# A change to a kernel

A Trainium2 kernel in raw Bass. Each change is traced through the code before it is run; then its result is given, and at the end why.

## The inputs

From the reference program:

~~~python
D_MODEL = 1024
BATCH = 1
SEQ = 256
DEPTH = 2
CONV_WIDTH = D_MODEL // 2
CONV_GROUPS = 8
CONV_KERNEL = 31
N_HEADS = 8
HEAD_DIM = 64
N_KV_HEADS = 2
GQA = N_HEADS // N_KV_HEADS
ATTN_WIDTH = N_HEADS * HEAD_DIM
KV_WIDTH = N_KV_HEADS * HEAD_DIM
MIX_WIDTH = CONV_WIDTH + ATTN_WIDTH
N_BRANCH = 3
IN_WIDTH = 2 * CONV_WIDTH + ATTN_WIDTH + 6 * KV_WIDTH + N_HEADS * N_BRANCH
CMP_BLOCK = 32
CMP_STRIDE = 16
CMP_HIDDEN = 256
SEL_BLOCK = 64
SEL_TOPK = 8
WINDOW = 512
Q_BLOCK = 128
FORCE_BONUS = 1e4
NEG_INF = -1e30
D_FF = 2816
N_EXPERTS = 8
TOP_K = 2
D_FF_EXPERT = 3584
N_DENSE = (DEPTH + 1) // 2
N_MOE = DEPTH // 2
EPS = 1e-6
kernel_name = "hymba_conformer_nsa_moe_block"
_drawn_inputs = setup_inputs
def setup_inputs(seed: int = 0) -> dict:
    key = jax.random.key(seed)
    ks = jax.random.split(key, 32)
    def nrm(k, shape, scale):
        return jax.random.normal(k, shape, jnp.float32) * scale
    L, Dh = DEPTH, HEAD_DIM
    return {
        "x": nrm(ks[0], (BATCH, SEQ, D_MODEL), 1.0),
        "attn_norm_g": 1.0 + nrm(ks[1], (L, D_MODEL), 0.02),
        "w_in": nrm(ks[2], (L, D_MODEL, IN_WIDTH), D_MODEL ** -0.5),
        "conv_dw_w": nrm(ks[3], (L, CONV_KERNEL, CONV_WIDTH), CONV_KERNEL ** -0.5),
        "conv_dw_b": nrm(ks[4], (L, CONV_WIDTH), 0.02),
        "conv_ln_g": 1.0 + nrm(ks[5], (L, CONV_WIDTH), 0.02),
        "conv_ln_b": nrm(ks[6], (L, CONV_WIDTH), 0.02),
        "q_norm_g": 1.0 + nrm(ks[7], (L, Dh), 0.02),
        "k_norm_g": 1.0 + nrm(ks[8], (L, N_BRANCH, Dh), 0.02),
        "cmp_pos_k": nrm(ks[9], (L, CMP_BLOCK, Dh), 0.1),
        "cmp_pos_v": nrm(ks[10], (L, CMP_BLOCK, Dh), 0.1),
        "cmp_k_w1": nrm(ks[11], (L, CMP_BLOCK * Dh, CMP_HIDDEN), (CMP_BLOCK * Dh) ** -0.5),
        "cmp_k_b1": nrm(ks[12], (L, CMP_HIDDEN), 0.02),
        "cmp_k_w2": nrm(ks[13], (L, CMP_HIDDEN, Dh), CMP_HIDDEN ** -0.5),
        "cmp_k_b2": nrm(ks[14], (L, Dh), 0.02),
        "cmp_v_w1": nrm(ks[15], (L, CMP_BLOCK * Dh, CMP_HIDDEN), (CMP_BLOCK * Dh) ** -0.5),
        "cmp_v_b1": nrm(ks[16], (L, CMP_HIDDEN), 0.02),
        "cmp_v_w2": nrm(ks[17], (L, CMP_HIDDEN, Dh), CMP_HIDDEN ** -0.5),
        "cmp_v_b2": nrm(ks[18], (L, Dh), 0.02),
        "w_out": nrm(ks[19], (L, MIX_WIDTH, D_MODEL), MIX_WIDTH ** -0.5),
        "ffn_norm_g": 1.0 + nrm(ks[20], (L, D_MODEL), 0.02),
        "dense_w1": nrm(ks[21], (N_DENSE, D_MODEL, D_FF), D_MODEL ** -0.5),
        "dense_w3": nrm(ks[22], (N_DENSE, D_MODEL, D_FF), D_MODEL ** -0.5),
        "dense_w2": nrm(ks[23], (N_DENSE, D_FF, D_MODEL), D_FF ** -0.5),
        "router_w": nrm(ks[24], (N_MOE, D_MODEL, N_EXPERTS), D_MODEL ** -0.5),
        "moe_w1": nrm(ks[25], (N_MOE, N_EXPERTS, D_MODEL, D_FF_EXPERT), D_MODEL ** -0.5),
        "moe_w3": nrm(ks[26], (N_MOE, N_EXPERTS, D_MODEL, D_FF_EXPERT), D_MODEL ** -0.5),
        "moe_w2": nrm(ks[27], (N_MOE, N_EXPERTS, D_FF_EXPERT, D_MODEL), D_FF_EXPERT ** -0.5),
    }
def setup_inputs(seed=0):
    import zlib
    import numpy as np
    out = dict(_drawn_inputs(seed))
    spreads = {}
    factors = {'q_norm_g': 2.689,
     'k_norm_g': 4.149,
     'cmp_pos_k': 3.113,
     'cmp_k_b1': 8.0,
     'cmp_k_b2': 6.557,
     'cmp_v_b1': 2.822,
     'cmp_v_b2': 3.737}
    for name, (base, spread) in spreads.items():
        noise = np.random.default_rng([zlib.crc32(name.encode()), seed]).standard_normal(out[name].shape)
        drawn = base * np.exp(spread * noise) if base else spread * noise
        out[name] = __import__('jax').numpy.asarray(drawn.astype(out[name].dtype))
    for name, factor in factors.items():
        out[name] = (out[name] * factor).astype(out[name].dtype)
    return out
~~~

## The kernel

This version passes the check below. Parts that the changes do not touch are left out, as marked.

~~~python
from contextlib import ExitStack
import concourse.bass as bass
from concourse import mybir
P = 128
BANK = 512
ALU = mybir.AluOpType
ACT = mybir.ActivationFunctionType
F32 = mybir.dt.float32
F32R = mybir.dt.float32r
I32 = mybir.dt.int32
AX_X = mybir.AxisListType.X
NEG = -1e30
EPS = 1e-6
def hymba_trunk(nc, x, w_in, cmp_k_w1, cmp_v_w1, w_out, dense_w1, dense_w3, dense_w2,
                moe_w1, moe_w3, moe_w2, small, rows, router, out):
    S, D = x.shape
    L = w_in.shape[0]
    CONV = w_out.shape[1] // 2
    HD, KV, G = 64, 2, 4
# ... lines 20 to 22 left out
    NCMP = (S - CMP_BLOCK) // CMP_STRIDE + 1
    CPAD = 32
    MC = CPAD + NCMP
    HID = cmp_k_w1.shape[2]
# ... lines 27 to 29 left out
    KD = D // P
    NH = D // BANK
# ... lines 32 to 37 left out
    FCH = FE // BANK
# ... lines 39 to 42 left out
    col, at = {}, 0
# ... lines 44 to 48 left out
    SLOTS, SLOT, PIECE, RAW, SPLIT = 4, 8 * BANK, 4 * BANK, 7, 3
    DG = 2 * P
    NDG = FD // DG
# ... lines 52 to 63 left out
    slot_of = {key: n for n, key in enumerate(slots)}
    halved = [key for key in slots if key[0] == "win" and key[2] < 2]
    turn_of = {key: len([o for o in slots[:n + 1] if o not in halved and slot_of[o] % SLOTS == n % SLOTS])
               for n, key in enumerate(slots)}
    piece_of = {key: n for n, key in enumerate(pieces)}
    BASE = len(pieces)
# ... lines 70 to 76 stand in the diff
    HALF, QUARTER = P // 2, P // 4
    SHARED = tuple(((2, n * QUARTER, QUARTER, 0), (n, HALF, QUARTER, QUARTER), (n, 0, QUARTER, HALF),
                    (n, QUARTER, QUARTER, HALF + QUARTER)) for n in range(2))
    MIXED = (((0, 0, P, 0),), ((1, 0, HALF, 0), (2, 0, HALF, HALF)))
    PAIRED = (((0, 0, HALF, 0), (1, 0, HALF, HALF)),)
    WHOLE = (((0, 0, P, 0),), ((0, P, P, 0),))
# ... lines 83 to 129 stand in the diff
            at.append(at[-1] + n)
        return at, again
    PARTS = tally([len(order) for order in FETCH], len(FETCH_AGAIN))
    USES = tally([len(uses(lanes)) for lanes in LANES], len(uses(WHOLE)))
    STEPS = tally([FCH * len(lanes) for lanes in LANES], FCH * len(WHOLE))
    OWN, FOUR = tally([len(lanes) for lanes in LANES], len(WHOLE)), tally([4] * TURNS, 4)
    COPIED = tally([2 * len(lanes) for lanes in LANES], 2 * len(WHOLE))
    SUMS = tally([2 * BLOCKS * len(lanes) for lanes in LANES], 2 * BLOCKS * len(WHOLE))
    SELECTS = tally([NT * sum(len(readers(lane)) for lane in lanes) for lanes in LANES], NT * len(WHOLE))
    def places():
        free, got, filled = list(FIRST_PARTS), [], [0] * RING
        until = {}
        for t, lanes in enumerate(LANES):
            last = last_uses(lanes)
            for what in FETCH[t]:
                if free:
                    s, after = free.pop(0), None
# ... lines 147 to 149 left out
                until[s] = USES[0][t] + last[what]
                filled[s] += 1
# ... lines 152 to 157 stand in the diff
            return ctx.enter_context(nc.sbuf_tensor(name, shape, dt))
        def sem(name):
# ... lines 160 to 162 left out
        assert SHIFT * 4 == 64
# ... lines 164 to 173 left out
        ident = sb("ident", [P, P])
        before = sb("before", [P, P])
# ... lines 176 to 213 left out
        def carve(sizes):
            at, got = 0, []
# ... lines 216 to 252 left out
        hn_flat = hn[:].rearrange("p i d -> p (i d)")
# ... lines 254 to 261 left out
        cpT = sq_[:, 0:NT * BANK].rearrange("p (i n) -> p i n", i=NT)
# ... lines 263 to 265 left out
        hT_hi, hT_lo = sb_d("hT_hi", [P, KD, S], F32R), sb_d("hT_lo", [P, KD, S], F32R)
        dact_hi, dact_lo = sb_d("dact_hi", [P, 2, 2, S], F32R), sb_d("dact_lo", [P, 2, 2, S], F32R)
        dsg, dact = sb_d("dsg", [P, 2, 2 * S]), sb_d("dact", [P, 2, 2 * S])
        dense_phase.close()
# ... lines 270 to 277 stand in the diff
        selT = sb_e("selT", [P, 2, S])
        slot_weight = sb_e("slot_weight", [P, 2])
        key, rank, room, extra = sb_e("key", [P, E]), sb_e("rank", [P, E]), sb_e("room", [P, E]), sb_e("extra", [P, E])
        above, perm = sb_e("above", [P, E, E]), sb_e("perm", [P, E, E])
        moved = sb_e("moved", [P, NT, E, E])
# ... lines 283 to 289 stand in the diff
        glu_arrived = [sem(f"glu{h}_arrived") for h in range(2)]
        slot_arrived = [sem(f"slot{s}_arrived") for s in range(SLOTS)]
        piece_arrived = [sem(f"piece{s}_arrived") for s in range(RAW)]
        part_arrived = [sem(f"part{s}_arrived") for s in range(RING)]
# ... lines 294 to 323 left out
        w_hi_ready, w_lo_ready, w_used = sem("w_hi_ready"), sem("w_lo_ready"), sem("w_used")
# ... lines 325 to 333 left out
        sg_ready, act_ready = sem("sg_ready"), sem("act_ready")
        actT_psum, actT_ready = sem("actT_psum"), sem("actT_ready")
        sel_ready, own_psum, own_ready = sem("sel_ready"), sem("own_psum"), sem("own_ready")
        xs_psum, xs_ready = sem("xs_psum"), sem("xs_ready")
        down_psum, summed, back_psum, added = sem("down_psum"), sem("summed"), sem("back_psum"), sem("added")
# ... lines 339 to 366 left out
        def last_read(key):
            kind, l, c = key
# ... lines 369 to 373 left out
        def wait_slot(eng, kind, l, c):
            n = slot_of[kind, l, c]
            eng.wait_ge(slot_arrived[n % SLOTS], 16 * turn_of[kind, l, c])
        def wait_raw(eng, t):
            eng.wait_ge(piece_arrived[t % RAW], 16 * (t // RAW + 1))
        def part(s):
            if s < 2 * SLOTS:
                home, at = ring, s
            elif s < 2 * SLOTS + 2 * SPLIT:
                home, at = scratch, s - 2 * SLOTS
            else:
                home, at = ring_more, s - 2 * SLOTS - 2 * SPLIT
            return home[:, at * PIECE:(at + 1) * PIECE]
        def nth(j, counts, n):
            at, again = counts
            return at[j] + n if isinstance(j, int) else j * again + (at[TURNS] + n)
        def used(j, lanes, key):
            return nth(j, USES, BASE + uses(lanes).index(key) + 1)
        def step(lanes, c, n, sub=0):
# ... lines 393 to 404 stand in the diff
            if isinstance(j, int):
                s, turn, _ = PLACE[PARTS[0][j] + PART[j][key]]
# ... lines 407 to 413 stand in the diff
            return slice(n * P + tile[3], n * P + tile[3] + tile[2])
        units = [(0, 0, 0, 4), (0, 1, 0, 4), (1, 0, 0, 2), (1, 0, 2, 2), (1, 1, 0, 2), (1, 1, 2, 2)]
# ... lines 416 to 422 left out
        GLU_BANK = (0, 6, 7, 5)
        Z_COUNT, Z_BANK = ((5, 6), (1, 2), (3, 4)), ((0, 5), (2, 1), (4, 3))
        MEAN_BANK, VAR_BANK, DEV_BANK = (0, 1), (4, 6), (3, 1)
        ZDUP_BANK, HID_BANK, KC_BANK, CS_BANK = (6, 7), 2, 6, 7
        Q_BANK, K_BANK, CPT_BANK, O_BANK = (4, 0), (1, 3), (4, 6), (3, 0)
        Q_TURN, K_TURN, CONV_COUNT = (2, 4), (1, 3), (94, 124)
        S_BANK = ((7, 5), (4, 2), (1, 3), (6, 5), (2, 0), (1, 7))
        PT_BANK = ((0, 7), (4, 5), (4, 6), (5, 6), (5, 6), (0, 7))
# ... lines 431 to 437 stand in the diff
        def _(sp):
            for i in range(NT):
                sp.dma_start(x_sb[:, i, :], x[i * P:(i + 1) * P, :]).then_inc(x_loaded[i], 16)
            tenant = {}
            for key in stream:
                if key in slot_of:
                    n = slot_of[key]
                    parts, dst, arrived = (2 * (n % SLOTS), 2 * (n % SLOTS) + 1), slot(n), slot_arrived[n % SLOTS]
                else:
                    t = piece_of[key]
                    parts, dst, arrived = (place(t),), raw(t), piece_arrived[t % RAW]
                for before_it in dict.fromkeys(tenant[q] for q in parts if q in tenant):
                    sp.wait_ge(*last_read(before_it))
                tenant.update({q: key for q in parts})
                src, k, m = source(*key)
                dst = dst[:, 0:k * m].rearrange("p (k n) -> p k n", k=k)
                if key in halved:
                    sp.dma_start(dst[:, :, 0:S], src[:, :, 0:S]).then_inc(glu_arrived[0], 16)
                    if key[2] == 1:
                        for c in range(2):
                            sp.dma_start(view("win", key[1], c)[:, :, S:BANK],
                                         source("win", key[1], c)[0][:, :, S:BANK]).then_inc(glu_arrived[1], 16)
                else:
                    sp.dma_start(dst, src).then_inc(arrived, 16)
# ... lines 462 to 464 left out
            def fetch(w, s, kind, c, at):
                w1, w3, w2 = w
                if kind == "e2":
                    f = CHUNK[c] * FB + 2 * at
# ... lines 469 to 477 stand in the diff
                for m, (kind, c, half, who) in enumerate(FETCH[t], PARTS[0][t]):
                    s, _, after = PLACE[m]
                    if after is not None:
                        sp.wait_ge(w_used, BASE + after)
                    elif s in tenant:
                        sp.wait_ge(*last_read(tenant[s]))
                    elif s < 2 * SLOTS + 2 * SPLIT:
                        sp.wait_ge(o_psum, NT * L)
                    else:
                        sp.wait_ge(*last_read(("wout", L - 1, NH - 1)))
                    if who not in w:
                        if RANKS[t][who] == 0:
                            w[who] = weights(0)
                        else:
                            sp.wait_ge(order_ready, 1)
# ... lines 493 to 495 left out
            sp.wait_ge(trips_ready, 1)
            more = sp.value_load(trips_i[0:1, 0:1], min_val=0, max_val=1)
            with sp.If(more > 0):
                freed = [last_uses(WHOLE)[key] for key in FETCH_AGAIN]
                sp.wait_ge(w_used, BASE + USES[0][TURNS])
                with sp.Fori(0, E) as j:
                    w = weights(j)
                    for m, (kind, c, half, _) in enumerate(FETCH_AGAIN):
# ... lines 504 to 510 stand in the diff
                n, i = divmod(q, NT)
                sp.wait_ge(added, FOUR[0][TURNS - 1] + q + 1)
                sp.dma_start(out[i * P:(i + 1) * P, n * BANK:(n + 1) * BANK],
                             x_sb[:, i, n * BANK:(n + 1) * BANK]).then_inc(stored, 16)
            sp.wait_ge(stored, 16 * NT * NH)
        @block.gpsimd
        def _(pl):
            nc.gpsimd.memset(ident[:], 0.0).then_inc(const_step, 1)
# ... lines 519 to 534 left out
            nc.gpsimd.memset(tie[:, 0:1], float(16 * S * E)).then_inc(tie_ready, 1)
# ... lines 536 to 553 left out
            for l in range(L):
# ... lines 555 to 559 left out
                def squares(h):
                    pl.wait_ge(centred_ready, 2 * l + h + 1)
                    part = slice(2 * h, 2 * h + 2)
# ... lines 563 to 609 left out
        def _(sc):
# ... lines 611 to 635 left out
            for l in range(L):
# ... lines 637 to 812 left out
                if l == 0:
                    for g in range(NDG + 1):
                        if g >= 1:
                            sc.wait_ge(dact_ready, g)
                            if g >= 3:
                                sc.wait_ge(w_used, piece_of["d2", 0, g - 3] + 1)
# ... lines 819 to 821 left out
                        if g < NDG:
                            sc.wait_ge(w_used, piece_of["d1", 0, g] + 1)
# ... lines 824 to 829 left out
            for q in range(4):
                i, h = divmod(q, 2)
                sc.wait_ge(hback_psum, q + 1)
                nc.scalar.copy(h_rows[:, i, h * BANK:(h + 1) * BANK], bank[HBACK_BANK[q]][:]).then_inc(h_ready, 1)
            sc.wait_ge(lse_ready, 1)
            nc.scalar.activation(rv[:, 3, :], rv[:, 2, :], ACT.Exp).then_inc(lexp_ready, 1)
            nc.scalar.activation(cstat[:, 1:2], ones[:, 0:1], ACT.Silu)
            def gathered(j, lanes, q):
# ... lines 838 to 877 stand in the diff
                turn(t, LANES[t], LANES[t + 1] if t + 1 < TURNS else None)
            sc.wait_ge(trips_ready, 1)
            more = sc.value_load(trips_i[0:1, 0:1], min_val=0, max_val=1)
            with sc.If(more > 0):
                with sc.Fori(0, E) as j:
                    nc.scalar.activation(cstat[:, 1:2], ones[:, 0:1], ACT.Silu)
                    for q in range(4):
                        gathered(j, WHOLE, q)
                    turn(j, WHOLE)
        @block.vector
        def _(dv):
# ... lines 889 to 905 left out
            def normalise(m):
# ... lines 907 to 911 left out
                if m > 0:
                    dv.wait_ge(w_used, BASE)
# ... lines 914 to 933 left out
            def add_to_x(b, i, n):
                part = x_sb[:, i, n * BANK:(n + 1) * BANK]
# ... lines 936 to 1275 left out
            def chosen_slots(slots, numbers, column):
                for i in range(NT):
                    V.tensor_scalar(sel[:, i, slots], numbers, pos_tab[:, i, bass.ds(column, 1)], None,
                                    ALU.is_equal).then_inc(sel_ready, 1)
# ... lines 1280 to 1291 left out
            def select_again(j):
                dv.wait_ge(own_psum, nth(j, OWN, 0))
# ... lines 1294 to 1314 left out
            link(V.tensor_reduce(mcount[:, 0:1], order_f[:], AX_X, ALU.max))
            link(V.tensor_scalar(mcount[:, 0:1], mcount[:, 0:1], 0.0, None, ALU.is_gt))
# ... lines 1317 to 1360 stand in the diff
            more = dv.value_load(trips_i[0:1, 0:1], min_val=0, max_val=1)
            with dv.If(more > 0):
                with dv.Fori(0, E) as j:
                    select_again(j)
                    turn(j, WHOLE)
                    add_back(j)
        @block.tensor
        def _(pe):
# ... lines 1369 to 1386 left out
            for l in range(L):
# ... lines 1388 to 1395 left out
                def z_product(c, i):
# ... lines 1397 to 1399 left out
                    dst = bank[Z_BANK[c][i]][:, 0:w.shape[2]]
                    if c == 2:
                        product(dst, lambda k: hT[:, k, r], lambda k: w[:, k, :], range(KD)).then_inc(z_psum, 1)
                        return
                    for part in range(2):
                        pe.wait_ge(z_lo_ready, 4 * l + 2 * (1 - c) + part + 1)
# ... lines 1406 to 1411 left out
                def glu_product(c):
# ... lines 1413 to 1416 left out
                    if c in glu_hi:
                        for half in range(2):
                            pe.wait_ge(glu_lo_ready, 4 * l + 2 * (c - 1) + half + 1)
                            dst, hi, lo = bank[GLU_BANK[c]][:, half * S:(half + 1) * S], glu_hi[c][:, half], glu_lo[c][:, half]
# ... lines 1421 to 1703 left out
                if l == 1:
# ... lines 1705 to 1708 left out
                    route(1, range(4, KD)).then_inc(logit_psum, 1)
                    token_rows(1)
                if l == 0:
                    keep_busy(3, 20)
                    pe.wait_ge(hTs_ready, 3)
                    def up(kind, g):
                        t = piece_of[kind, 0, g]
                        pe.wait_ge(w_lo_ready, t + 1)
                        if g >= 2:
                            pe.wait_ge(dact_ready, g - 1)
                        hi, lo = split_views(t, KD)
                        for f in range(2):
                            dst = bank[(4 if kind == "d1" else 6) + g % 2][:, f * S:(f + 1) * S]
                            c = slice(f * P, (f + 1) * P)
                            for k in range(KD):
                                if k == KD // 2:
                                    pe.wait_ge(hTs_ready, 4)
                                T.matmul(dst, hi[:, k, c], hT_hi[:, k, :], start=(k == 0), stop=False)
                                T.matmul(dst, hi[:, k, c], hT_lo[:, k, :], start=False, stop=False)
                                last = T.matmul(dst, lo[:, k, c], hT_hi[:, k, :], start=False, stop=(k == KD - 1))
                        last.then_inc(w_used, 1)
                    def down(g):
                        t = piece_of["d2", 0, g]
                        pe.wait_ge(w_lo_ready, t + 1)
                        pe.wait_ge(dact_lo_ready, g + 1)
                        hi, lo = split_views(t, 2)
                        order = [(f, n, i) for f in range(2) for n in range(NH) for i in range(NT)]
                        if g == NDG - 1:
                            order.sort(key=lambda o: o[2])
                        for f, n, i in order:
                            first, end = g == 0 and f == 0, g == NDG - 1 and f == 1
                            c = slice(n * BANK, (n + 1) * BANK)
                            dst, r = bank[2 * n + i][:], slice(i * P, (i + 1) * P)
                            T.matmul(dst, dact_hi[:, g % 2, f, r], hi[:, f, c], start=first, stop=False)
                            T.matmul(dst, dact_hi[:, g % 2, f, r], lo[:, f, c], start=False, stop=False)
                            last = T.matmul(dst, dact_lo[:, g % 2, f, r], hi[:, f, c], start=False, stop=end)
                            if end and (n, i) == (NH - 1, 0):
                                last.then_inc(dense_done, 1)
                        last.then_inc(w_used, 1)
                    for g in range(NDG):
                        up("d1", g)
                        up("d3", g)
                        if g >= 1:
                            down(g - 1)
                    down(NDG - 1)
            keep_busy(2, 5)
            pe.wait_ge(chosen_ready, 1)
            chosen = rt[:, 5]
            T.matmul(bank[POS_BANK][:, COUNT0:COUNT0 + E], ones[:], chosen[:, 0, :], start=True, stop=False)
# ... lines 1758 to 1836 stand in the diff
                    for tile in lanes[n]:
                        last = T.matmul(bank[b][rows_of(tile), S:S + 1], sel[:, i, slots_of(n, tile)],
                                        wgt_tab[:, i, bass.ds(columns[tile[0]], 1)], start=(i == 0), stop=(i == NT - 1))
# ... lines 1840 to 1892 stand in the diff
            pe.wait_ge(trips_ready, 1)
            more = pe.value_load(trips_i[0:1, 0:1], min_val=0, max_val=1)
# ... lines 1895 to 1902 stand in the diff
    import numpy as np
# ... lines 1904 to 1907 left out
    B, S, D = a["x"].shape
    L, P = a["w_in"].shape[0], 128
    HD, KV, G = 64, 2, 4
    def cols(v):
# ... lines 1912 to 1937 left out
    for name, v in args:
        v = np.ascontiguousarray(v)
        arrays["in_" + name] = v
        aps.append(nc.dram_tensor("in_" + name, v.shape, mb.dt.from_np(v.dtype), kind="ExternalInput").ap())
# ... lines 1942 to 1945 left out
~~~

## The check

Each version is built for the chip and then run in the instruction-level simulator with its race detector on. The run must end, and the outputs must be finite and agree with the reference within bounds. A version can fail by a data race, a semaphore race, a deadlock, NaN or inf, wrong values, a read of memory that it has not written, or a refusal by the build. The simulator fills memory that was never written with NaN and refuses most reads of bytes that still belong to an earlier tile.

## Change 1, to the kernel above

~~~diff
--- before.py
+++ after.py
@@ -70,7 +70,7 @@
     assert E == 8 and BASE % SPLIT == 0
     RING, EXTRA, RING_AGAIN = 16, 2, 14
     FIRST_PARTS = (4, 5, 6, 7, 8, 9, 10, 11, 12, 13, 0, 1, 2, 3, 14, 15)
-    SUBS = (2, 2, 2, 1)
+    SUBS = (4, 3)
     BLOCKS = len(SUBS)
     CHUNK = tuple(sum(SUBS[:c]) for c in range(BLOCKS))
     assert sum(SUBS) == FCH
@@ -83,47 +83,46 @@
     RANKS = ((0, 2, 3), (1, 4, 5), (6, 7))
     LANES = (SHARED, MIXED, PAIRED)
     TURNS = len(LANES)
-    LEAD = 5
+    EARLY = 10
     def readers(lane):
         return tuple(dict.fromkeys(tile[0] for tile in lane))
+    def pieces_of(kind, c):
+        return 2 * SUBS[c] if kind == "e2" else KD
     def uses(lanes):
         order = []
-        def up(kind, c, n):
-            order.extend((kind, c, part, x, n) for part in range(2 * SUBS[c]) for x in readers(lanes[n]))
-        def down(c, n):
-            order.extend(("e2", c, part, x, n) for part in range(2 * SUBS[c]) for x in readers(lanes[n]))
         for c in range(BLOCKS):
-            for n in range(len(lanes)):
-                up("e1", c, n)
-                if c >= 1 and n == len(lanes) - 1 and n > 0:
-                    down(c - 1, 0)
-            for n in range(len(lanes)):
-                up("e3", c, n)
-                if c >= 1 and n == len(lanes) - 1:
-                    down(c - 1, n)
-        for n in range(len(lanes)):
-            down(BLOCKS - 1, n)
+            for kind in ("e1", "e3", "e2"):
+                for n in range(len(lanes)):
+                    order.extend((kind, c, part, x, n) for part in range(pieces_of(kind, c)) for x in readers(lanes[n]))
         return order
-    def fetches(lanes, lead):
+    def fetches(lanes, early):
         order = list(dict.fromkeys(key[:4] for key in uses(lanes)))
-        if lead == 0:
-            return order
-        own = [key for key in order if key[3] == 0 and key[0] != "e2"]
-        got, ahead, met = own[:2 * lead], own[2 * lead:], 0
-        for key in order:
-            if key not in own:
-                got.append(key)
-            else:
-                met += 1
-                if met > lead and ahead:
-                    got.append(ahead.pop(0))
-        return got + ahead
+        own = [key for key in order if key[3] == 0 and key[0] != "e2"][:early]
+        return own + [key for key in order if key not in own]
     def last_uses(lanes):
         return {key[:4]: n + 1 for n, key in enumerate(uses(lanes))}
-    FETCH = [fetches(lanes, LEAD if t == 0 else 0) for t, lanes in enumerate(LANES)]
+    FETCH = [fetches(lanes, EARLY if t == 0 else 0) for t, lanes in enumerate(LANES)]
     FETCH_AGAIN = fetches(WHOLE, 0)
     PART = [{key: m for m, key in enumerate(order)} for order in FETCH]
     PART_AGAIN = {key: m for m, key in enumerate(FETCH_AGAIN)}
+    def phases(lanes, scattering, gathering, at):
+        order = []
+        for c in range(BLOCKS):
+            for n in range(len(lanes)):
+                order.append(("e1", c, n))
+                if scattering and (c, n) == (0, 0):
+                    order.append("back")
+            order += [("e3", c, n) for n in range(len(lanes))]
+            if gathering and c == BLOCKS - 1:
+                order.append("xs")
+            order += [("e2", c, n) for n in range(len(lanes))]
+        return {what: (at + m) % 2 for m, what in enumerate(order)}
+    SIDE, at = [], 1
+    for t, lanes in enumerate(LANES):
+        SIDE.append(phases(lanes, t > 0, t + 1 < TURNS, at))
+        at += len(SIDE[t])
+    SIDE_AFTER, SIDE_AGAIN = at % 2, phases(WHOLE, False, False, 1)
+    assert len(SIDE_AGAIN) % 2 == 0
     def tally(each_turn, again):
         at = [0]
         for n in each_turn:
@@ -152,6 +151,8 @@
                 got.append((s, filled[s], after))
         return got, filled
     PLACE, FILLED = places()
+    AGAIN = len(FETCH_AGAIN)
+    FILLED_AGAIN = [len(range(s, AGAIN, RING_AGAIN)) for s in range(RING_AGAIN)]
     ctx = ExitStack()
     with ctx:
         def sb(name, shape, dt=F32):
@@ -270,8 +271,8 @@
         def sb_e(name, shape, dt=F32):
             return expert_phase.enter_context(nc.sbuf_tensor(name, shape, dt))
         h_rows = sb_e("h_rows", [P, NT, D])
-        actT = sb_e("actT", [P, 2, 2 * BANK])
-        act = sb_e("act", [P, 2, 2 * BANK])
+        actT = sb_e("actT", [P, 4 * BANK])
+        act_more = sb_e("act_more", [P, 4 * BANK])
         ring_more = sb_e("ring_more", [P, EXTRA * PIECE])
         ye = sb_e("ye", [P, 2, D])
         sel = sb_e("sel", [P, NT, 2 * P])
@@ -283,7 +284,7 @@
         order_f, order_i = sb_e("order_f", [P, E]), sb_e("order_i", [P, E], I32)
         iota_x = sb_e("iota_x", [P, QUARTER + HALF])
         xs = hT
-        sg = hn_flat[:, 0:4 * BANK].rearrange("p (a n) -> p a n", a=2)
+        act = (hn_flat[:, 0:4 * BANK], act_more[:])
         expert_phase.close()
         bank = [ctx.enter_context(nc.psum_tensor(f"bank{b}", [P, BANK], F32)) for b in range(8)]
         x_loaded, par_loaded = [sem(f"x{i}_loaded") for i in range(NT)], sem("par_loaded")
@@ -393,12 +394,22 @@
             return CHUNK[c] * len(lanes) + n * SUBS[c] + sub
         def sums(lanes, c, n):
             return 2 * (c * len(lanes) + n)
-        def up_pair(lanes, kind, c, n):
-            return UP_PAIR[((2 * c + (kind == "e3")) * len(lanes) + n) % 3]
-        def turn_bank(lanes, c, n, sub):
-            return DOWN_BANK[sub if c < BLOCKS - 1 else n]
-        def last_part(c):
-            return 2 * SUBS[c] - 1
+        def banks(j, what):
+            return SIDES[SIDE[j][what] if isinstance(j, int) else SIDE_AGAIN[what]]
+        def gather_banks(j):
+            return SIDES[SIDE[j - 1]["xs"] if isinstance(j, int) and j > 0 else 0]
+        def scatter_banks(j):
+            return SIDES[(SIDE[j + 1]["back"] if j + 1 < TURNS else SIDE_AFTER) if isinstance(j, int) else 1]
+        def turn_bank(j, c, n, sub):
+            return banks(j, ("e2", c, n))[(sub + 2) % 4]
+        def down_bank(j, c, n, h):
+            return banks(j, ("e2", c, n))[2 + h]
+        def up_done(j, lanes, kind, c, n):
+            return used(j, lanes, (kind, c, KD - 1, readers(lanes[n])[-1], n))
+        def all_steps(j, lanes, c, n):
+            return nth(j, STEPS, step(lanes, c, n, SUBS[c] - 1) + 1)
+        def all_sums(j, lanes, c, n):
+            return nth(j, SUMS, sums(lanes, c, n) + 2)
         def part_place(j, key):
             return PLACE[PARTS[0][j] + PART[j][key]][0] if isinstance(j, int) else PART_AGAIN[key] % RING_AGAIN
         def wait_part(eng, j, key):
@@ -407,7 +418,7 @@
                 eng.wait_ge(part_arrived[s], 16 * turn)
             else:
                 turn, s = divmod(PART_AGAIN[key], RING_AGAIN)
-                eng.wait_ge(part_arrived[s], j * (16 * (PARTS[1] // RING_AGAIN)) + 16 * (FILLED[s] + turn + 1))
+                eng.wait_ge(part_arrived[s], j * (16 * FILLED_AGAIN[s]) + 16 * (FILLED[s] + turn + 1))
         def rows_of(tile):
             return slice(tile[3], tile[3] + tile[2])
         def slots_of(n, tile):
@@ -431,7 +442,7 @@
         WO_BANK = ((4, 3), (2, 5))
         TR_BANK = ((4, 5, 6, 7), (0, 6, 7, 1))
         LN0 = 24
-        UP_PAIR, DOWN_BANK, XS_BANK, BACK_BANK = ((0, 1), (2, 3), (4, 5)), (6, 7), (2, 3, 4, 5), (6, 7, 4, 5)
+        SIDES = ((0, 1, 2, 3), (4, 5, 6, 7))
         HBACK_BANK, POS_BANK, COUNT0 = (3, 4, 6, 5), 1, 32
         block = ctx.enter_context(nc.Block())
         @block.sync
@@ -469,9 +480,9 @@
                     src = w2[f * P:(f + 2) * P, :].rearrange("(p k) n -> p k n", k=2)
                     dst = part(s).rearrange("p (k n) -> p k n", k=2)
                 else:
-                    k, n = 4 // SUBS[c], SUBS[c] * BANK
-                    src = (w1 if kind == "e1" else w3)[:, k * at:k * at + k, CHUNK[c] * BANK:CHUNK[c] * BANK + n]
-                    dst = part(s).rearrange("p (k n) -> p k n", k=k)
+                    n = SUBS[c] * BANK
+                    src = (w1 if kind == "e1" else w3)[:, at, CHUNK[c] * BANK:CHUNK[c] * BANK + n]
+                    dst = part(s)[:, 0:n]
                 sp.dma_start(dst, src).then_inc(part_arrived[s], 16)
             for t in range(TURNS):
                 w = {}
@@ -504,7 +515,8 @@
                         if m >= RING_AGAIN:
                             sp.wait_ge(w_used, nth(j, USES, BASE + freed[m - RING_AGAIN]))
                         else:
-                            sp.wait_ge(w_used, nth(j, USES, BASE + freed[m - RING_AGAIN] - USES[1]))
+                            last = m + RING_AGAIN * (FILLED_AGAIN[m] - 1)
+                            sp.wait_ge(w_used, nth(j, USES, BASE + freed[last] - USES[1]))
                         fetch(w, m % RING_AGAIN, kind, c, half)
                 sp.wait_ge(added, FOUR[0][TURNS] + E * FOUR[1])
             for q in range(NT * NH):
@@ -838,40 +850,34 @@
                 sc.wait_ge(xs_psum, nth(j, FOUR, q + 1))
                 width = len(lanes) * P
                 nc.scalar.copy(xs[:, 2 * q:2 * q + 2, 0:width],
-                               bank[XS_BANK[q]][:].rearrange("p (k s) -> p k s", k=2)[:, :, 0:width]).then_inc(xs_ready, 1)
+                               bank[gather_banks(j)[q]][:].rearrange("p (k s) -> p k s", k=2)[:, :, 0:width]).then_inc(xs_ready, 1)
             def silu(j, lanes, c, n):
-                sc.wait_ge(w_used, used(j, lanes, ("e1", c, last_part(c), readers(lanes[n])[-1], n)))
-                if c >= 1:
-                    sc.wait_ge(act_ready, nth(j, STEPS, step(lanes, c - 1, n, SUBS[c - 1] - 1) + 1))
+                sc.wait_ge(w_used, up_done(j, lanes, "e1", c, n))
                 for sub in range(SUBS[c]):
-                    nc.scalar.activation(sg[:, n, sub * BANK:(sub + 1) * BANK], bank[up_pair(lanes, "e1", c, n)[sub]][:],
+                    nc.scalar.activation(act[n][:, sub * BANK:(sub + 1) * BANK], bank[banks(j, ("e1", c, n))[sub]][:],
                                          ACT.Silu).then_inc(sg_ready, 1)
             def turned(j, lanes, c, n):
                 for sub in range(SUBS[c]):
                     sc.wait_ge(actT_psum, nth(j, STEPS, step(lanes, c, n, sub) + 1))
-                    b = turn_bank(lanes, c, n, sub)
-                    nc.scalar.copy(actT[:, n, sub * BANK:(sub + 1) * BANK], bank[b][:]).then_inc(actT_ready, 1)
+                    nc.scalar.copy(actT[:, sub * BANK:(sub + 1) * BANK],
+                                   bank[turn_bank(j, c, n, sub)][:]).then_inc(actT_ready, 1)
             def own_slots(j, n):
                 sc.wait_ge(own_psum, nth(j, OWN, n + 1))
-                nc.scalar.copy(selT[:, n, :], bank[DOWN_BANK[n]][:, 0:S]).then_inc(own_ready, 1)
-                nc.scalar.copy(slot_weight[:, n:n + 1], bank[DOWN_BANK[n]][:, S:S + 1]).then_inc(own_ready, 1)
+                b = bank[banks(j, ("e2", 0, 0))[n]]
+                nc.scalar.copy(selT[:, n, :], b[:, 0:S]).then_inc(own_ready, 1)
+                nc.scalar.copy(slot_weight[:, n:n + 1], b[:, S:S + 1]).then_inc(own_ready, 1)
             def turn(j, lanes, following=None):
                 for c in range(BLOCKS):
-                    silu(j, lanes, c, 0)
-                    if c >= 1:
-                        turned(j, lanes, c - 1, 0)
-                    for n in range(1, len(lanes)):
+                    for n in range(len(lanes)):
                         silu(j, lanes, c, n)
-                        if c >= 1:
-                            turned(j, lanes, c - 1, n)
                     if c == 0:
                         for n in range(len(lanes)):
                             own_slots(j, n)
-                if following is not None:
-                    for q in range(4):
-                        gathered(j + 1, following, q)
-                for n in range(len(lanes)):
-                    turned(j, lanes, BLOCKS - 1, n)
+                    if c == BLOCKS - 1 and following is not None:
+                        for q in range(4):
+                            gathered(j + 1, following, q)
+                    for n in range(len(lanes)):
+                        turned(j, lanes, c, n)
             for q in range(4):
                 gathered(0, LANES[0], q)
             for t in range(TURNS):
@@ -1317,44 +1323,41 @@
             V.tensor_copy(trips_i[:], mcount[:, 0:1]).then_inc(trips_ready, 1)
             dv.wait_ge(trips_ready, 1)
             def gated(j, lanes, c, n):
-                dv.wait_ge(w_used, used(j, lanes, ("e3", c, last_part(c), readers(lanes[n])[-1], n)))
+                dv.wait_ge(w_used, up_done(j, lanes, "e3", c, n))
                 for sub in range(SUBS[c]):
                     dv.wait_ge(sg_ready, nth(j, STEPS, step(lanes, c, n, sub) + 1))
                     cols = slice(sub * BANK, (sub + 1) * BANK)
-                    V.tensor_tensor(act[:, n, cols], sg[:, n, cols], bank[up_pair(lanes, "e3", c, n)[sub]][:],
+                    V.tensor_tensor(act[n][:, cols], act[n][:, cols], bank[banks(j, ("e3", c, n))[sub]][:],
                                     ALU.mult).then_inc(act_ready, 1)
             def summing(j, lanes, c, n):
-                dv.wait_ge(w_used, used(j, lanes, ("e2", c, last_part(c), readers(lanes[n])[-1], n)))
+                dv.wait_ge(w_used, used(j, lanes, ("e2", c, 2 * SUBS[c] - 1, readers(lanes[n])[-1], n)))
                 if c == 0:
                     dv.wait_ge(own_ready, nth(j, COPIED, 2 * (n + 1)))
                 for h in range(NH):
                     cols = slice(h * BANK, (h + 1) * BANK)
+                    b = bank[down_bank(j, c, n, h)]
                     if c == 0:
-                        V.tensor_scalar(ye[:, n, cols], bank[DOWN_BANK[h]][:], slot_weight[:, n:n + 1], None,
+                        V.tensor_scalar(ye[:, n, cols], b[:], slot_weight[:, n:n + 1], None,
                                         ALU.mult).then_inc(summed, 1)
                     else:
                         dv.wait_ge(summed, nth(j, SUMS, sums(lanes, c - 1, n) + h + 1))
-                        V.scalar_tensor_tensor(out=ye[:, n, cols], in0=bank[DOWN_BANK[h]][:], scalar=slot_weight[:, n:n + 1],
+                        V.scalar_tensor_tensor(out=ye[:, n, cols], in0=b[:], scalar=slot_weight[:, n:n + 1],
                                                in1=ye[:, n, cols], op0=ALU.mult, op1=ALU.add).then_inc(summed, 1)
             def add_back(j):
-                for q, b in enumerate(BACK_BANK):
+                for q, b in enumerate(scatter_banks(j)):
                     n, i = divmod(q, NT)
                     dv.wait_ge(back_psum, nth(j, FOUR, q + 1))
                     add_to_x(b, i, n).then_inc(added, 1)
             def turn(j, lanes, following=None):
+                if isinstance(j, int) and j > 0:
+                    add_back(j - 1)
                 for c in range(BLOCKS):
-                    if c == 0 and isinstance(j, int) and j > 0:
-                        add_back(j - 1)
-                    if c >= 1 and len(lanes) > 1:
-                        summing(j, lanes, c - 1, 0)
                     for n in range(len(lanes)):
                         gated(j, lanes, c, n)
-                    if c >= 1:
-                        summing(j, lanes, c - 1, len(lanes) - 1)
-                    if c == 1 and following is not None:
+                    for n in range(len(lanes)):
+                        summing(j, lanes, c, n)
+                    if c == 0 and following is not None:
                         select(following)
-                for n in range(len(lanes)):
-                    summing(j, lanes, BLOCKS - 1, n)
             for t in range(TURNS):
                 turn(t, LANES[t], t + 1 if t + 1 < TURNS else None)
             add_back(TURNS - 1)
@@ -1758,79 +1761,96 @@
             T.matmul(bank[POS_BANK][:, COUNT0:COUNT0 + E], ones[:], chosen[:, 1, :], start=False, stop=True)
             T.matmul(bank[POS_BANK][:, 0:NT * E], before[:], chosen.rearrange("p i e -> p (i e)"), start=True, stop=False)
             T.matmul(bank[POS_BANK][:, E:2 * E], ones[:], chosen[:, 0, :], start=False, stop=True).then_inc(pos_psum, 1)
-            def gather(lanes, q):
+            def gather(j, lanes, q):
                 width = len(lanes) * P
                 for k in range(2):
                     kk = 2 * q + k
                     for i in range(NT):
-                        last = T.matmul(bank[XS_BANK[q]][:, k * S:k * S + width], h_rows[:, i, kk * P:(kk + 1) * P],
+                        last = T.matmul(bank[gather_banks(j)[q]][:, k * S:k * S + width], h_rows[:, i, kk * P:(kk + 1) * P],
                                         sel[:, i, 0:width], start=(i == 0), stop=(i == NT - 1))
                 last.then_inc(xs_psum, 1)
-            def piece(j, key):
-                return part(part_place(j, key)).rearrange("p (k n) -> p k n", k=2 if key[0] == "e2" else 4)
             def arrived(j, lanes, n, kind, c, at):
                 w = {}
                 for x in readers(lanes[n]):
                     if x not in [y for lane in lanes[:n] for y in readers(lane)]:
                         wait_part(pe, j, (kind, c, at, x))
-                    k = 2 if kind == "e2" else 4 // SUBS[c]
-                    w[x] = part(part_place(j, (kind, c, at, x))).rearrange("p (k n) -> p k n", k=k)
+                    w[x] = part(part_place(j, (kind, c, at, x)))
                 return w
             def last_tiles(lane):
                 return [max(t for t, tile in enumerate(lane) if tile[0] == x) for x in readers(lane)]
-            def up(j, lanes, kind, c, n):
-                number = (2 * c + (kind == "e3")) * len(lanes) + n
-                if number >= 3:
-                    (c0, third), n0 = divmod((number - 3) // len(lanes), 2), (number - 3) % len(lanes)
-                    pe.wait_ge(act_ready if third else sg_ready, nth(j, STEPS, step(lanes, c0, n0, SUBS[c0] - 1) + 1))
-                subs, ks = SUBS[c], 4 // SUBS[c]
-                for at in range(2 * subs):
-                    if number == 0:
-                        pe.wait_ge(xs_ready, nth(j, FOUR, 3 if ks * at < KD // 2 else 4))
-                    w = arrived(j, lanes, n, kind, c, at)
-                    for k in range(ks):
-                        kk = ks * at + k
-                        for sub in range(subs):
-                            dst = bank[up_pair(lanes, kind, c, n)[sub]]
-                            for t, tile in enumerate(lanes[n]):
-                                mm = T.matmul(dst[rows_of(tile), :], xs[:, kk, slots_of(n, tile)],
-                                              w[tile[0]][:, k, sub * BANK:(sub + 1) * BANK],
-                                              start=(kk == 0), stop=(kk == KD - 1))
-                                if k == ks - 1 and sub == subs - 1 and t in last_tiles(lanes[n]):
-                                    mm.then_inc(w_used, 1)
-            def transposes(j, lanes, c, n):
-                if c == 0 and n == 0:
-                    pe.wait_ge(own_ready, nth(j, COPIED, 2 * len(lanes)))
-                elif c < BLOCKS - 1 or n == 0:
-                    before_it = sums(lanes, c, n)
-                    pe.wait_ge(summed, nth(j, SUMS, before_it))
+            def vacated(j, lanes, kind, c, n, scattering):
+                single = len(lanes) == 1
+                if kind == "e1" and c == 0 and n == 0:
+                    if isinstance(j, int) and j > 0:
+                        pe.wait_ge(summed, SUMS[0][j] - 2)
+                elif kind == "e1" and c == 0:
+                    if scattering:
+                        pe.wait_ge(sg_ready, all_steps(j, lanes, 0, 0))
+                elif kind == "e1" and single:
+                    pe.wait_ge(act_ready, all_steps(j, lanes, c - 1, 0))
+                elif kind == "e1":
+                    pe.wait_ge(summed, all_sums(j, lanes, c - 1, n))
+                elif single and c >= 1:
+                    pe.wait_ge(summed, all_sums(j, lanes, c - 1, 0))
+                elif scattering and not single and c == 0 and n == 0:
+                    pe.wait_ge(added, nth(j, FOUR, 0))
+                else:
+                    pe.wait_ge(sg_ready, all_steps(j, lanes, c, n))
+            def up(j, lanes, kind, c, n, scattering):
+                vacated(j, lanes, kind, c, n, scattering)
+                for kk in range(KD):
+                    if kind == "e1" and c == 0 and n == 0 and kk % 2 == 0:
+                        pe.wait_ge(xs_ready, nth(j, FOUR, kk // 2 + 1))
+                    w = arrived(j, lanes, n, kind, c, kk)
+                    for sub in range(SUBS[c]):
+                        dst = bank[banks(j, (kind, c, n))[sub]]
+                        for t, tile in enumerate(lanes[n]):
+                            mm = T.matmul(dst[rows_of(tile), :], xs[:, kk, slots_of(n, tile)],
+                                          w[tile[0]][:, sub * BANK:(sub + 1) * BANK],
+                                          start=(kk == 0), stop=(kk == KD - 1))
+                            if sub == SUBS[c] - 1 and t in last_tiles(lanes[n]):
+                                mm.then_inc(w_used, 1)
+            def transposes(j, lanes, c, n, gathering):
+                if gathering and c == BLOCKS - 1:
+                    if n == 0:
+                        pe.wait_ge(act_ready, all_steps(j, lanes, c, len(lanes) - 1))
+                    else:
+                        pe.wait_ge(xs_ready, FOUR[0][j + 2])
+                elif n > 0:
+                    pe.wait_ge(act_ready, all_steps(j, lanes, c, n))
                 for sub in range(SUBS[c]):
                     pe.wait_ge(act_ready, nth(j, STEPS, step(lanes, c, n, sub) + 1))
+                    if c == 0 and n == 0 and sub == 2:
+                        pe.wait_ge(own_ready, nth(j, COPIED, 2 * len(lanes)))
                     for k in range(FB):
                         f = (sub * FB + k // 2 * 2) * P + k % 2
-                        last = T.transpose(bank[turn_bank(lanes, c, n, sub)][:, k * P:(k + 1) * P],
-                                           act[:, n, f:f + 2 * P - 1:2], ident[:])
+                        last = T.transpose(bank[turn_bank(j, c, n, sub)][:, k * P:(k + 1) * P],
+                                           act[n][:, f:f + 2 * P - 1:2], ident[:])
                     last.then_inc(actT_psum, 1)
             def down(j, lanes, c, n):
-                pe.wait_ge(actT_ready, nth(j, STEPS, step(lanes, c, n if c < BLOCKS - 1 else len(lanes) - 1, SUBS[c] - 1) + 1))
-                if c == BLOCKS - 1 and n > 0:
-                    pe.wait_ge(summed, nth(j, SUMS, sums(lanes, c, n)))
                 parts = 2 * SUBS[c]
                 for at in range(parts):
+                    if at % 2 == 0:
+                        sub = max(at // 2, 1)
+                        pe.wait_ge(actT_ready, nth(j, STEPS, step(lanes, c, n, sub) + 1))
                     w = arrived(j, lanes, n, "e2", c, at)
                     for k in range(2):
                         f0 = (2 * at + k) * P
                         start, end = at == 0 and k == 0, at == parts - 1 and k == 1
                         for h in range(NH):
                             for t, tile in enumerate(lanes[n]):
-                                mm = T.matmul(bank[DOWN_BANK[h]][rows_of(tile), :],
-                                              actT[:, n, f0 + tile[3]:f0 + tile[3] + tile[2]],
-                                              w[tile[0]][:, k, h * BANK:(h + 1) * BANK], start=start, stop=end)
+                                mm = T.matmul(bank[down_bank(j, c, n, h)][rows_of(tile), :],
+                                              actT[:, f0 + tile[3]:f0 + tile[3] + tile[2]],
+                                              w[tile[0]][:, k * D + h * BANK:k * D + (h + 1) * BANK], start=start, stop=end)
                                 if k == 1 and h == NH - 1 and t in last_tiles(lanes[n]):
                                     mm.then_inc(w_used, 1)
-            def own_slots(j, lanes, n, columns):
-                b = DOWN_BANK[n]
+            def own_slots(j, lanes, n, columns, scattering):
+                b = banks(j, ("e2", 0, 0))[n]
                 pe.wait_ge(trips_ready, 1)
+                if len(lanes) == 1 and scattering:
+                    pe.wait_ge(added, nth(j, FOUR, 0))
+                elif len(lanes) > 1:
+                    pe.wait_ge(act_ready, all_steps(j, lanes, 0, 0))
                 for i in range(NT):
                     T.transpose(bank[b][:, i * P:(i + 1) * P], sel[:, i, n * P:(n + 1) * P], ident[:])
                 for i in range(NT):
@@ -1840,53 +1860,37 @@
                 last.then_inc(own_psum, 1)
             def scatter(j, lanes):
                 pe.wait_ge(summed, nth(j, SUMS, 2 * BLOCKS * len(lanes)))
-                for q, b in enumerate(BACK_BANK):
+                for q, b in enumerate(scatter_banks(j)):
                     h, i = divmod(q, NT)
                     for n in range(len(lanes)):
                         last = T.matmul(bank[b][:], selT[:, n, i * P:(i + 1) * P], ye[:, n, h * BANK:(h + 1) * BANK],
                                         start=(n == 0), stop=(n == len(lanes) - 1))
                     last.then_inc(back_psum, 1)
             def turn(j, lanes, columns, previous=None, following=None):
+                scattering = previous is not None
                 for c in range(BLOCKS):
-                    up(j, lanes, "e1", c, 0)
-                    if c == 0 and previous is not None:
-                        scatter(j - 1, previous)
-                    if c >= 1:
-                        transposes(j, lanes, c - 1, 0)
-                    if len(lanes) > 1:
-                        up(j, lanes, "e1", c, 1)
-                        if c >= 1:
-                            down(j, lanes, c - 1, 0)
-                    if c == 0 and not (isinstance(j, int) and j == 0):
-                        pe.wait_ge(added, nth(j, FOUR, 0))
-                    up(j, lanes, "e3", c, 0)
+                    for n in range(len(lanes)):
+                        up(j, lanes, "e1", c, n, scattering)
+                        if scattering and c == 0 and n == 0:
+                            scatter(j - 1, previous)
+                    for n in range(len(lanes)):
+                        up(j, lanes, "e3", c, n, scattering)
                     if c == 0:
-                        own_slots(j, lanes, 0, columns)
-                    if len(lanes) > 1:
-                        if c >= 1:
-                            transposes(j, lanes, c - 1, 1)
-                        up(j, lanes, "e3", c, 1)
-                        if c == 0:
-                            own_slots(j, lanes, 1, columns)
-                    if c >= 1:
-                        down(j, lanes, c - 1, len(lanes) - 1)
-                if following is not None:
-                    pe.wait_ge(sel_ready, SELECTS[0][j + 2])
-                    pe.wait_ge(sg_ready, STEPS[0][j + 1])
-                    gather(following, 0)
-                    gather(following, 1)
-                    pe.wait_ge(act_ready, STEPS[0][j + 1] - 1)
-                    gather(following, 2)
-                    gather(following, 3)
-                for n in range(len(lanes)):
-                    transposes(j, lanes, BLOCKS - 1, n)
-                for n in range(len(lanes)):
-                    down(j, lanes, BLOCKS - 1, n)
+                        for n in range(len(lanes)):
+                            own_slots(j, lanes, n, columns, scattering)
+                    if c == BLOCKS - 1 and following is not None:
+                        pe.wait_ge(sel_ready, SELECTS[0][j + 2])
+                        pe.wait_ge(act_ready, all_steps(j, lanes, c, 0))
+                        for q in range(4):
+                            gather(j + 1, following, q)
+                    for n in range(len(lanes)):
+                        transposes(j, lanes, c, n, following is not None)
+                        down(j, lanes, c, n)
             keep_busy(2, 3)
             pe.wait_ge(sel_ready, SELECTS[0][1])
             pe.wait_ge(h_ready, 4)
             for q in range(4):
-                gather(LANES[0], q)
+                gather(0, LANES[0], q)
             for t in range(TURNS):
                 turn(t, LANES[t], RANKS[t], LANES[t - 1] if t > 0 else None, LANES[t + 1] if t + 1 < TURNS else None)
             scatter(TURNS - 1, LANES[TURNS - 1])
@@ -1895,8 +1899,9 @@
             with pe.If(more > 0):
                 with pe.Fori(0, E) as j:
                     pe.wait_ge(sel_ready, nth(j, SELECTS, SELECTS[1]))
+                    pe.wait_ge(added, nth(j, FOUR, 0))
                     for q in range(4):
-                        gather(WHOLE, q)
+                        gather(j, WHOLE, q)
                     turn(j, WHOLE, (j + E,))
                     scatter(j, WHOLE)
 def kernel(**inputs):
~~~

### Trace

1. The diff, hunk by hunk.
- `SUBS = (4, 3)`: two blocks of 4 and 3 sub-banks instead of four blocks.
- `LEAD` becomes `EARLY`; `uses` and `fetches` are reordered to e1, e3, e2 per block. `phases`, `SIDE` and `SIDE_AGAIN` alternate PSUM halves.
- `FILLED_AGAIN`, `AGAIN`: per-slot ring counts for the repeat loop.
- `actT` becomes one 4*BANK buffer shared by the lanes; `act` is `hn_flat` plus `act_more`; `sg` disappears.
- Helpers `banks`, `gather_banks`, `scatter_banks`, `turn_bank`, `down_bank`, `up_done`, `all_steps` and `all_sums` appear, with `SIDES` = banks 0-3 and 4-7.
- SP: an up piece is one k row of 2048 or 1536 columns.
- Scalar: Silu goes into `act[n]`; copies use new banks and a new order.
- Vector: in-place multiply; sums per block; `select` at c=0.
- Tensor: `vacated`, and new waits in `transposes`, `down`, `own_slots`, `gather` and `scatter`.

2. Space and piece shapes. `actT` and `act_more` are 2048 fp32 each, as the old `actT` and `act` were, so there is no growth. PIECE is 2048. c=0 uses 4*512 = 2048. c=1 uses 1536 columns from 2048 to 3584, the end of the expert width. For e2 in c=1, f = 16+2*at reaches 26, plus 2 gives 28 blocks. The flat view `k * D + h * BANK` matches "p (k n)" with n=1024. Shapes agree.

3. Sides by hand. Turn 0 starts at 1: e1(0,0) 1, e1(0,1) 0, e3(0,0) 1, e3(0,1) 0, e2(0,0) 1, e2(0,1) 0, e1(1,0) 1, e1(1,1) 0, e3(1,0) 1, e3(1,1) 0, xs 1, e2(1,0) 0, e2(1,1) 1: 13 entries, at=14. Turn 1: e1(0,0) 0, back 1, e1(0,1) 0, then e3(0,0) 1 and onwards as turn 0: at=28. Turn 2, one lane: e1(0,0) 0, back 1, e3(0,0) 0, e2(0,0) 1, e1(1,0) 0, e3(1,0) 1, e2(1,0) 0: at=35. The repeat loop has 12 entries from 1.

4. Turn 0, c=0. Do ups overwrite unread banks? e1(0,0) is on 4-7 and the gather on 0-3. e1(0,1) on 0-3 follows the wait for `xs_ready` 4. e3(0,0) waits `sg_ready` 4 and e3(0,1) waits 8. `own_slots` writes banks 4 and 5 after `act_ready` 4, so all of e3(0,0) is read. `transposes(0,0)` uses 6,7,4,5 and waits `own_ready` before sub 2. `down` uses 6,7 after `sub = max(at // 2, 1)`, so both copies are out. `transposes(0,1)` waits `act_ready` 8. Closed.

5. Turn 0, c=1. e1(1,0) waits `summed` 2 and e1(1,1) waits 4. The gather on 4-7 waits `all_steps(j, lanes, c, 0)` = 8+2+1 = 11, so e3(1,0) is read. `transposes(1,0)` on 2,3,0 waits 14, the last lane's product. `transposes(1,1)` on 6,7,4 waits `xs_ready` 8. Each bank's reader is named.

6. Shared `actT`: can the copy for lane 1 overwrite what `down` of lane 0 reads? The copy waits `actT_psum` from transposes issued after that `down`. The Trainium skill's TensorE page says matmuls complete in program order, so the increment covers the reads. The same chain covers `act[n]`: Silu of c=1 waits for an up issued after the transposes of c=0.

7. Turn 1. e1(0,0) waits `SUMS[0][1] - 2` = 6, which is the sum of (1,0). The scatter waits 8 and writes 4-7. e1(0,1), on the same side as e1(0,0), waits `sg_ready`. e3(0,0) waits `added` 4, reached by `add_back(0)` at the start of the Vector turn. `ye` and `selT` are rewritten only behind PE work issued after the scatter. Nothing is open.

8. Ring. Turn 0 fetches ten expert-rank-0 pieces, then eight of rank 2. The 17th fetch can take the slot of e1 part 0 of rank 0, whose use needs only pieces already fetched. Rank 2 holds eight slots until lane 1; 16 suffice. The placing loop's middle lines are left out. In the repeat loop 46 pieces over 14 slots give 4 fills for s<4 and 3 otherwise, as `FILLED_AGAIN` says. No deadlock is seen.

9. Turn 2, c=0. e3(0,0) reuses side 0 after `sg_ready` of all four subs. `own_slots` on bank 4 waits `added` 8, which frees 4-7. The transposes go to 6,7,4,5 and the `down` to 6,7. e1(1,0) on 0,1,2 waits `act_ready` of all c=0 steps. e3(1,0) on 4,5,6 waits `summed` of c=0. That branch of `vacated` carries no `sg_ready` wait.

10. Turn 2, `transposes(2, lanes, 1, 0, False)`, side 0. It skips both leading waits, as gathering is false and n is 0. Sub 0 waits `act_ready` for step 4+0, plus 1, and writes bank `(0 + 2) % 4` = 2. Bank 2 last held e1(1,0) sub 2, read by Silu as the third activation. Who orders that read before the transpose? `act_ready` for sub 0 comes from `gated` sub 0, which waits `sg_ready` for sub 0 only (`step(lanes, c, n, sub) + 1`) and for e3's `w_used`. Silu sub 2 posts two increments later.

11. Another path is sought. e3(1,0) waited on `summed` from block 0, which precedes e1(1,0). `arrived` waits on DMAs gated by `w_used`, a PE semaphore. `own_ready` and `xs_ready` are older. No scalar increment after Silu sub 2 reaches PE before the first transpose. e3's 24 matmuls make the overlap unlikely in time, but elapsed time is no order. By the Trainium skill's PSUM page, a TensorE write and a ScalarE access on one bank and quadrant must be guarded by bank.

12. The same line in the repeat loop: e2(1,0) is on side 1, and transpose sub 0 goes to bank 6 after `act_ready` of sub 0 only, while Vector reads e3(1,0) sub 2 from bank 6. e3(1,1) waits `sg_ready`, not `act_ready`. This is a second unordered pair, reached only if `more > 0`. The inputs may not take that branch; turn 2 always runs.

13. Operands. The in-place multiply has one PSUM input and writes SBUF, which is legal. Silu writes SBUF from PSUM, also legal. Counts for `w_used` in `uses` match the emission order e1 lanes, e3 lanes, e2 lanes with `transposes` between.

14. Weighing. Values, counts and ring appear consistent, and no cycle was found. The fault met first is the bank 2 pair in turn 2: the PE transpose of block 1 sub 0 against the ScalarE Silu read of sub 2. It lies on an always-run path and no wait orders it. The remaining doubt is whether the detector flags it, since the read normally finishes long before. The forecast is a data race on PSUM.

Verdict before the run: it fails with a data race (chance of passing: 35 in 100).

### Result

The version failed with a data race.

~~~text
PsumBankConflict: PSUM bank conflict (core 0): PE WRITE(bank2) and the earlier Activation READ(bank2) both use PSUM bank 2, partitions 0-31, and nothing orders them: the earlier instruction is Activation instruction #363 and engine PE is only synchronized with Activation instructions through #361.
Prior Instruction I-2907 : ACT Activation out=[dt.float32@hn_set+1024:[[2048, 128], [1, 512]]] in=[dt.float32@bank2_set:[[512, 128], [1, 512]], 0, 1, 0] func=ActivationFunctionType.Silu  update:S[sg_ready]++1
Current Instruction I-10249 :  PE Matmult wait:S[act_ready]>=33 out=[dt.float32@bank2_set:[[512, 128], [1, 128]]] in=[dt.float32@ident_set:[[128, 128], [1, 128]], dt.float32@hn_set:[[2048, 128], [2, 128]]] start_tensor_calc=True stop_tensor_calc=True is_transpose=True tile_size=(128, 128) tile_position=(0, 0) 
~~~

## Trying a fix

Step 10 found this fault: `act_ready>=33` is 28 + 4 + 1, turn 2's block 1 sub 0, while Activation #363 is Silu sub 2, reading bank 2. Step 12's bank 6 pair is the same slip. Waiting for the block's last `act_ready` before its first transpose closes both.

~~~diff
--- before.py
+++ after.py
@@ -1817,5 +1817,5 @@
                     else:
                         pe.wait_ge(xs_ready, FOUR[0][j + 2])
-                elif n > 0:
+                elif n > 0 or c > 0:
                     pe.wait_ge(act_ready, all_steps(j, lanes, c, n))
                 for sub in range(SUBS[c]):
~~~

In turn 2 the new wait is for 28 + 7 = 35. Vector posts that only after waiting for `sg_ready` of sub 2, so the Silu read is ordered too; in the repeat loop it orders the read of bank 6 directly. No count changes, and `gated` needs nothing from these transposes, so no cycle appears. The last scatter finds banks 4-7 read. The remaining risk is a fault in the untested tail or in a left-out line. Chance of passing: 86 in 100.

The patched version passed the check.

The run confirms that the bank 2 fault is gone; the patched version was not run on a chip. The wait cures it but orders more than turn 2 needs, where `sg_ready` 35 would do: the first transpose now also waits for the products of subs 1 and 2, an overlap given up. In the repeat loop the patch waits for the last product of lane 0 in the block, `all_steps(j, lanes, c, n)` with n = 0, and not for the block's last `act_ready`. For bank 6 that product is exactly what is needed, but the run does not show that `more > 0` was taken.

## Why change 1 failed

The deciding rule is order by bank and quadrant, from the message and the Trainium skill's PSUM page. Before the change the transposes used banks 6 and 7 of `DOWN_BANK`, apart from the 0 to 5 of `UP_PAIR`. That page says overlapping TensorE writes and ScalarE reads raise an error and mostly give wrong data. On a chip the Silu could meet that; whether the two meet in time was not run.

The trace in hindsight. The forecast was right, and step 10 decided it, with the same bank and the same pair of instructions.

Step 1 is false where it names `scatter` among the places with new waits: its one wait, on `summed`, stood there before, and only its banks change. The new wait on `added` for the gather stands in the repeat loop before the calls of `gather`, not in that function. Step 11 is false in "e3's 24 matmuls": the `PAIRED` lane has two tiles, so 8 rows of k times 3 subs times 2 tiles gives 48. The argument does not rest on it. Step 8 misnames the shared expert: the eight pieces that turn 0 fetches after the first ten, and that are kept until lane 1, belong to reader 2, which `RANKS[0]` maps to rank 3 and not to rank 2.

The doubt whether the detector flags an unlikely overlap is settled: it does. Step 12's second pair, bank 6 in the repeat loop, was not reported; the patched version does not have it, since `elif n > 0 or c > 0` there waits for all `act_ready` steps of lane 0. Step 8 left part of the ring placement open because its lines are left out.

To carry over. When PSUM banks are rotated so that a product of one sub-block lands in the bank of another, check that the wait before the write covers the reader of that bank's old sub-block, for every lane count and with the optional gather absent.
